# A change to a kernel

A Trainium2 kernel in Tile. Each change is traced through the code before it is run; then its result is given, and at the end why.

## The inputs

From the reference program:

~~~python
D_MODEL = 1024
BATCH = 1
SEQ = 2048
DEPTH = 1
DEC_BATCH = 8
DEC_SEQ = 16
PAST_LEN = 2048
CHUNK = 64
D_A = 1024
D_B = 1024
GMLP_CHUNK = 128
A_GROUPS = 8
A_GROUP_DIM = D_A // A_GROUPS
CONV_WIDTH = 31
CONV_HIST = CONV_WIDTH - 1
EPS = 1e-6
SPLITS = (D_A, 2 * D_A, 3 * D_A, 3 * D_A + D_B, 3 * D_A + 2 * D_B, 3 * D_A + 3 * D_B, 3 * D_A + 3 * D_B + D_MODEL)
IN_COLS = 3 * D_A + 3 * D_B + 2 * D_MODEL
kernel_name = 'streaming_gmlp_conformer_hybrid'
_first_inputs = setup_inputs
_narrow_inputs = setup_inputs
~~~

The reference program's inputs, by name, type and shape:

~~~text
x_prompt: float32 [1, 2048, 1024]
x_sample: float32 [8, 16, 1024]
state_conv: float32 [1, 8, 30, 1024]
c_prompt: float32 [1, 1024]
c_sample: float32 [8, 1024]
w_ada: float32 [1, 1024, 3072]
b_ada: float32 [1, 3072]
norm_g: float32 [1, 1024]
w_in: float32 [1, 1024, 8192]
b_in: float32 [1, 8192]
ln_v_g: float32 [1, 1024]
ln_v_b: float32 [1, 1024]
w_spatial: float32 [1, 8, 128, 128]
b_spatial: float32 [1, 8, 128]
conv_w: float32 [1, 31, 1024]
conv_b: float32 [1, 1024]
ln_c_g: float32 [1, 1024]
ln_c_b: float32 [1, 1024]
w_o_a: float32 [1, 1024, 1024]
w_o_b: float32 [1, 1024, 1024]
w_out: float32 [1, 1024, 1024]
final_g: float32 [1024]
~~~

## The kernel

This version passes the check below. Parts that the changes do not touch are left out, as marked.

~~~python
import heapq
from contextlib import ExitStack
import concourse.bass as bass
import concourse.tile as tile
from concourse import mybir
from concourse._compat import with_exitstack
from concourse.masks import make_identity
F32 = mybir.dt.float32
F32R = mybir.dt.float32r
AF = mybir.ActivationFunctionType
ALU = mybir.AluOpType
PSUM = bass.MemoryType.PSUM
P = 128
D = 1024
KC = D // P
NS = 8
LS = 16
SAMPLE = NS * LS
SEQ = 2048
TAPS = 31
HIST = TAPS - 1
# ... lines 22 to 27 stand in the diff
ADA = [(-3, False, False), (-0.5, True, True), (0.5, False, True), (1.5, False, False)]
XD = -6
# ... lines 30 to 38 stand in the diff
GROUPS = [(0, 768, 0), (0, 768, 768), (SAMPLE, 512, 1536)]
VC = 256
class Val:
    def __init__(self, plan, tag, shape, dt, name):
        self.plan, self.tag, self.shape, self.dt, self.name = plan, tag, shape, dt, name
        self.t = None
        self.uses = 0
        self.free_at = 0.0
        self.parts = {}
    def __getitem__(self, key):
        return self.t[key]
    def part(self, key):
        if key not in self.parts:
            self.parts[key] = Part(self)
        return self.parts[key]
# ... lines 54 to 58 left out
class Op:
    __slots__ = ("eng", "cost", "fn", "vals", "due", "nb", "step", "func", "n_deps", "users",
                 "ready", "seq", "lat")
class Plan:
# ... lines 63 to 77 left out
    def op(self, eng, cost, fn, reads=(), writes=(), due=0.0, nb=-1, step=None, func=None,
           commute=False, lat=0.0):
        o = Op()
        o.eng, o.cost, o.fn, o.due, o.nb, o.step, o.func = eng, cost, fn, due, nb, step, func
        o.lat = lat
        o.users, o.ready, o.seq = [], 0.0, len(self.ops)
        deps = set()
        vals = set()
        for x in reads:
            p = x if isinstance(x, Part) else x.part(None)
            vals.add(p.val)
            deps.update(p.writers)
            p.readers.append(o)
        for x in writes:
            p = x if isinstance(x, Part) else x.part(None)
            vals.add(p.val)
            if commute and p.commuting and not p.readers:
                p.writers.append(o)
                continue
            deps.update(p.readers)
            deps.update(p.writers)
            p.writers, p.readers, p.commuting = [o], [], commute
        deps.discard(o)
        for d in deps:
            d.users.append(o)
        o.n_deps = len(deps)
        o.vals = list(vals)
        for v in vals:
            v.uses += 1
        self.ops.append(o)
        return o
    def run(self):
# ... lines 110 to 122 left out
        at = 0
# ... lines 124 to 207 left out
def c_dve(n):
    return n / 960.0 + 0.13
def c_dve2(n):
    return n / 1920.0 + 0.13
def c_act(n, fixed=0.15):
    return n / 1200.0 + fixed
# ... lines 214 to 216 left out
def encoder_kernel(ctx: ExitStack, tc: tile.TileContext, xT, hist0, cT, w_ada, w_cols, w_v,
# ... lines 218 to 228 left out
    stp = ctx.enter_context(tc.tile_pool(name="st", bufs=2, space=PSUM))
# ... lines 230 to 242 left out
    def kd(shape, name):
        v = plan.val(None, shape, F32, name)
        v.t = drp.tile(shape, F32, name=name)
        v.uses = 1 << 30
        return v
    uid = [0]
    def slot(name, dt=F32):
        uid[0] += 1
        return plan.val("u", [P, UW], dt, f"{name}_{uid[0]}")
# ... lines 252 to 268 left out
    vec = kv([P, 15 * 8 + 24], "vec")
# ... lines 270 to 276 left out
    V_NORM, V_BIN, V_LVG, V_LVB, V_CB, V_LCG, V_LCB, V_FG, V_ADA = 0, 8, 72, 80, 88, 96, 104, 112, 120
    def col(base, j):
        return vec.t[:, base + j:base + j + 1]
    def dma(out_fn, in_ap, writes, nbytes, due=0.0, nb=-1, reads=(), extra=0.0):
        return op("sp", nbytes / 340e3 + extra, lambda: nc.sync.dma_start(out=out_fn(), in_=in_ap),
                  writes=writes, reads=reads, due=due, nb=nb, lat=2.0)
    def store(out_ap, in_fn, reads, nbytes, due):
        return op("sp", nbytes / 340e3, lambda: nc.sync.dma_start(out=out_ap, in_=in_fn()),
                  reads=reads, due=due, lat=2.0)
    step_no = [0]
    def new_step():
        step_no[0] += 1
        return step_no[0]
    dma(lambda: cin.t, cT, [cin], 36 * 1024, due=-9)
    dma(lambda: vec.t, vecs, [vec], 64 * 1024, due=-9)
    op("dve", 0.15, lambda: nc.vector.tensor_scalar(
        vec.t[:, V_ADA + 8:V_ADA + 16], vec.t[:, V_ADA + 8:V_ADA + 16], 1.0, None, op0=ALU.add),
       reads=[vec], writes=[vec], due=-9)
    op("pool", 0.5, lambda: make_identity(nc, ident.t), writes=[ident])
    op("dve", 0.1, lambda: nc.vector.tensor_tensor(fold.t, ident.t[:, :9], ident.t[:, 9:18], op=ALU.add),
       reads=[ident], writes=[fold], due=-9)
    op("pool", 0.3, lambda: nc.gpsimd.memset(ones.t, 1.0), writes=[ones])
    op("act", 0.3, lambda: nc.scalar.activation(ones_r.t, ones.t, AF.Copy), reads=[ones], writes=[ones_r],
       due=-6)
    op("pool", 0.2, lambda: nc.gpsimd.memset(half.t, -0.5), writes=[half])
    op("act", 0.3, lambda: nc.scalar.activation(cin.t, cin.t, AF.Silu), reads=[cin], writes=[cin],
       due=-9, func="silu")
    op("dve", 0.2, lambda: nc.vector.tensor_copy(cr.t[:, :, :9], cin.t), reads=[cin], writes=[cr], due=-9)
    op("dve", 0.2, lambda: nc.vector.tensor_tensor(
        cr.t[:, :, 9:], cin.t, cr.t[:, :, :9].bitcast(F32), op=ALU.subtract), reads=[cin, cr], writes=[cr], due=-9)
    def unit(name):
        uid[0] += 1
        return plan.val("ws", [P, D], F32R, f"{name}{uid[0]}")
    def raw(name):
        uid[0] += 1
        return plan.val("wr", [P, D], F32, f"{name}{uid[0]}")
# ... lines 313 to 321 stand in the diff
        def view(v):
            return v.t[:, :n].rearrange("p (a b) -> p a b", a=shape[0])
        dma(lambda: view(wr), src, [wr], n * P * 4, due=due - 2)
        halved(wr, lambda: wr.t[:, :n], wh, lambda: wh.t[:, :n], wl, lambda: wl.t[:, :n], n, due - 0.8)
        return wh, wl, view
    HB = D // 2
    kept = {}
    def weight_pair(wi, gi, due):
        us = [unit(f"w{i}") for i in range(7)]
        if wi in kept:
            store_ = kept[wi]
            for i, u in enumerate(us):
                op("sp", D * 512 / 340e3, lambda i=i, u=u: nc.sync.dma_start(
                    out=u.t.bitcast(F32), in_=store_.t[:, i, :]), reads=[store_.part(i)], writes=[u],
                   due=due - 2.5 + 0.25 * i, lat=2.0)
            return us
        r1, r2, ss = raw("ra"), raw("rb"), raw("rs")
        for r, i in ((r1, wi), (r2, wi + 1)):
            dma(lambda r=r: r.t, w_cols[i], [r], D * 512, due=due - 3)
        def tt(o, oh, a, ah, b, bh, sign, d):
            op("dve", c_dve(HB), lambda: nc.vector.tensor_tensor(
                o.t[:, oh * HB:oh * HB + HB], a.t[:, ah * HB:ah * HB + HB], b.t[:, bh * HB:bh * HB + HB],
                op=ALU.add if sign > 0 else ALU.subtract), reads=[a, b], writes=[o], due=d)
        d = due - 1.3
        halved(r1, lambda: r1.t, us[0], lambda: us[0].t, us[1], lambda: us[1].t, D, d)
        tt(ss, 1, r2, 0, r2, 1, 1, d)
        tt(ss, 0, ss, 1, r1, 0, -1, d + 0.1)
        halved(ss, lambda: ss.t, us[2], lambda: us[2].t, us[3], lambda: us[3].t, D, d + 0.3)
        tt(r2, 0, r1, 0, r2, 0, -1, d + 0.4)
# ... lines 351 to 361 stand in the diff
        for i, u in enumerate(us):
            op("sp", D * 512 / 340e3, lambda i=i, u=u: nc.sync.dma_start(
                out=store_.t[:, i, :], in_=u.t.bitcast(F32)), reads=[u], writes=[store_.part(i)],
               due=due + 0.25 * i, lat=2.0)
        return us
    AW = 256
    def ada(name, q, at, due, whole):
        ps = bank(f"ada{name}{q}")
# ... lines 370 to 376 stand in the diff
                        nc.tensor.matmul(ps.t[:9, :AW], cin.t[:, k, :], w.t[:, z * AW:(z + 1) * AW],
                                         start=(k == 0), stop=(k == KC - 1))
                op("pe", len(ks) * 0.43, mm4, reads=[w, cin], writes=[ps], due=due)
                continue
            wh, wl = slot("wah", F32R), slot("wal", F32R)
            op("act", c_act(m, 0.1), lambda w=w, wh=wh, m=m: nc.scalar.activation(
                wh.t[:, :m], w.t[:, :m], AF.Copy), reads=[w], writes=[wh], due=due)
            op("dve", c_dve(m), lambda w=w, wh=wh, wl=wl, m=m: nc.vector.tensor_tensor(
                wl.t[:, :m], w.t[:, :m], wh.t[:, :m].bitcast(F32), op=ALU.subtract),
               reads=[w, wh], writes=[wl], due=due)
            def mm(wh=wh, wl=wl, ks=ks):
                for z, k in enumerate(ks):
                    for i, x in enumerate((wh, wl)):
                        nc.tensor.matmul(ps.t[:18, :AW], cr.t[:, k, :], x.t[:, z * AW:(z + 1) * AW],
                                         start=(k == 0 and i == 0), stop=(k == KC - 1 and i == 1))
            op("pe", len(ks) * 0.22, mm, reads=[wh, wl, cr], writes=[ps], due=due)
        a = slot("ada")
        rows = 9 if whole else 18
        op("act", 0.35, lambda: nc.scalar.activation(a.t[:rows, :AW], ps.t[:rows, :AW], AF.Copy),
           reads=[ps], writes=[a], due=due)
        def tr():
            for i in range(2):
                nc.tensor.matmul(ps.t[:, AW + 9 * i:AW + 9 * i + 9], a.t[:rows, i * P:(i + 1) * P], fold.t[:rows, :],
# ... lines 400 to 402 left out
        for i in range(2):
            j = 2 * q + i
            if name == "scale":
                op("dve", 0.2, lambda i=i, j=j: nc.vector.tensor_scalar(
                    dst.t[:, j, :], ps.t[:, AW + 9 * i:AW + 9 * i + 9], col(V_ADA + 8, j), col(V_NORM, j),
# ... lines 408 to 421 left out
    def rstd(ps, nt, due, name, scale=1.0 / D):
# ... lines 423 to 430 left out
    def over_partitions(hi, lo, cuts, due, name, scale=1.0):
# ... lines 432 to 442 left out
    def spread(r, nt, cuts, due, name, direct=False):
# ... lines 444 to 468 left out
    def both(v):
        return [v.part(0), v.part(1)]
    def split(src, n, due, name):
        hi, lo = slot(f"{name}h", F32R), slot(f"{name}l", F32R)
# ... lines 473 to 478 left out
    def product(wi, acts, cuts, name):
        st = new_step()
        wh, wl, _ = weight(w_cols[wi].rearrange("p (k c) -> p k c", k=KC), (KC, P), st, name)
        ps = pair(name)
        state = {"n": 0}
        for k in range(KC):
            hi, lo = acts[k][:2]
            reads = acts[k][2] if len(acts[k]) > 2 else [hi, lo]
            def mm(k=k, hi=hi, lo=lo):
                first, last = state["n"] == 0, state["n"] == KC - 1
                state["n"] += 1
                ks = slice(k * P, (k + 1) * P)
                for i, (a, b) in enumerate(((wh, hi), (wh, lo), (wl, hi))):
                    for z, (c0, cw_) in enumerate(cuts):
                        nc.tensor.matmul(ps.t[:, z, :cw_], a.t[:, ks], b.t[:, c0:c0 + cw_],
                                         start=first and i == 0, stop=last and i == 2)
            op("pe", 3 * len(cuts) * c_mm(cuts[0][1]), mm, reads=[wh, wl, *reads], writes=[ps], due=st + k * 0.1,
               step=st, commute=True)
        return ps, st
    def p2(v, nh):
        return v.t[:, :2 * nh].rearrange("p (a b) -> p a b", a=2)
    def halves(n):
        return [(0, n // 2), (n // 2, n // 2)]
    def strassen(wi, bias, gi, hx, n, name, func=None, table=None, off=0):
        nh = n // 2
        st = new_step()
        st2 = new_step()
        x1h, x1l, x2h, x2l, x3h, x3l, x4 = weight_pair(wi, gi, st)
# ... lines 507 to 511 left out
        def prod(wn, xn, acc, part, first, step, due):
            wh, wl, ho, lo_ = W[wn]
            xs = [hx[xn, k] for k in range(4)]
            def mm():
                for k in range(4):
                    hi, lo, xo, _ = xs[k]
# ... lines 518 to 521 left out
            op("pe", 12 * c_mm(nh), mm, reads=[wh, wl] + [p for x in xs for p in x[3]], writes=[part],
               due=due, step=step)
        out = [slot(f"{name}{i}") for i in range(2)]
        def half(i, z):
            return out[i].t[:, off + z * nh:off + z * nh + nh]
        def snap(i, z, due, f=AF.Identity, t=None):
            op("act", c_act(nh, 0.28), lambda: nc.scalar.activation(half(i, z), B(), f, bias=col(bias, i)),
               reads=[bk, vec], writes=[out[i].part(z)], due=due, func=t)
# ... lines 530 to 537 left out
        op("dve", c_dve(nh), lambda: nc.vector.tensor_tensor(half(1, 1), C(), half(1, 1), op=ALU.add),
# ... lines 539 to 541 left out
        op("dve", c_dve(n), lambda: nc.vector.tensor_tensor(
            out[0].t[:, off:off + n].rearrange("p (a b) -> p a b", a=2), ac.t[:, :, :nh],
            out[0].t[:, off:off + n].rearrange("p (a b) -> p a b", a=2), op=ALU.add),
           reads=[pa, pc, *both(out[0])], writes=both(out[0]), due=st2 + 1)
        snap(1, 0, st2 + 1, func or AF.Identity, table)
        if func:
            op("act", c_act(nh), lambda: nc.scalar.activation(half(1, 1), half(1, 1), func),
               reads=[out[1].part(1)], writes=[out[1].part(1)], due=st2 + 1, func=table)
            op("act", c_act(n), lambda: nc.scalar.activation(
# ... lines 551 to 557 stand in the diff
           reads=parts_ or [v], writes=[a], due=due, lat=2.0)
    def get(x, j, n, due, nb):
        a, v = away[x, j], slot(f"{x}b")
        op("sp", n * 512 / 340e3, lambda: nc.sync.dma_start(out=v.t[:, :n], in_=a.t[:, :n]),
           reads=[a], writes=[v], due=due, nb=nb, lat=2.0)
        return v
    def segments(gi, b0, bn):
        ns, npr, p0 = GROUPS[gi]
        out = []
        if b0 < ns:
            out.append((0, b0, min(bn, ns - b0)))
        if b0 + bn > ns:
            a = max(b0, ns)
            out.append((a - b0, SAMPLE + p0 + a - ns, b0 + bn - a))
        return out
    def load_x(k, gi, b0, bn, due, nb):
        x = slot(f"x{k}")
        def go():
            for o, c, m in segments(gi, b0, bn):
                nc.sync.dma_start(out=x.t[:, o:o + m], in_=xT[k * P:(k + 1) * P, c:c + m])
        op("sp", bn * 512 / 340e3, go, writes=[x], due=due, nb=nb, lat=2.0)
        return x
    class H:
        def __init__(self, ns, n):
            self.n, self.nh = n, n // 2
            self.hi = [slot(f"h{k}h", F32R) for k in range(KC)]
            self.lo = [slot(f"h{k}l", F32R) for k in range(KC)]
            self.first = ["s", "pa"] if ns else ["pa"]
        def parts(self, k, halves_=(0, 1)):
            keys = (self.first if 0 in halves_ else []) + (["pb"] if 1 in halves_ else [])
            return [v.part(x) for v in (self.hi[k], self.lo[k]) for x in keys]
    def prepare(gi, due, nb, dr=None):
        ns, npr, _ = GROUPS[gi]
# ... lines 591 to 606 left out
        for k in range(KC):
            x = xs[k]
            dk = due + k * 0.1 if nb >= 0 else ADA[k // 2][0] + 0.05
            hi, lo = h.hi[k], h.lo[k]
# ... lines 611 to 638 left out
    def combined(h, due):
        n, nh = h.n, h.nh
        out, later = {}, []
        h3 = [[slot(f"t3{x}", F32R) for x in "hl"] for _ in range(2)]
        def two(o, oo, a, ao, b, bo, d):
            op("dve", c_dve(nh), lambda: nc.vector.tensor_tensor(
                o.t[:, oo:oo + nh], a.t[:, ao:ao + nh], b.t[:, bo:bo + nh], op=ALU.subtract),
               reads=[a, b], writes=[o], due=d)
        def parted(x, xo, m, hi, lo, o, hw, lw, d):
            op("act", c_act(m, 0.1), lambda: nc.scalar.activation(
                hi.t[:, o:o + m], x.t[:, xo:xo + m], AF.Copy), reads=[x], writes=[hw], due=d)
            op("dve", c_dve(m), lambda: nc.vector.tensor_tensor(
                lo.t[:, o:o + m], x.t[:, xo:xo + m], hi.t[:, o:o + m].bitcast(F32), op=ALU.subtract),
               reads=[x, hw], writes=[lw], due=d + 0.05)
        for k in range(4):
            d = due + k
            xa, xb = slot(f"ta{k}"), slot(f"tb{k}")
            for x, kk in ((xa, k), (xb, k + 4)):
                op("dve", c_dve(n), lambda x=x, kk=kk: nc.vector.tensor_tensor(
                    x.t[:, :n], h.hi[kk].t[:, :n].bitcast(F32), h.lo[kk].t[:, :n].bitcast(F32), op=ALU.add),
                   reads=h.parts(kk), writes=[x], due=d)
            two(xa, 0, xa, nh, xa, 0, d + 0.1)
            two(xa, nh, xb, nh, xa, nh, d + 0.2)
            two(xb, nh, xb, nh, xa, 0, d + 0.3)
            two(xb, 0, xb, 0, xb, nh, d + 0.4)
            h2 = [slot(f"t2{k}{x}", F32R) for x in "hl"]
            parted(xb, 0, n, h2[0], h2[1], 0, h2[0].part(None), h2[1].part(None), d + 0.5)
            a, b = h3[k // 2]
            z = k % 2
            parted(xa, nh, nh, a, b, z * nh, a.part(z), b.part(z), d + 0.6)
            later.append((k, xa))
            out["T4", k] = (*h2, 0, [h2[0], h2[1]])
            out["T2", k] = (*h2, nh, [h2[0], h2[1]])
            out["T3", k] = (a, b, z * nh, [a.part(z), b.part(z)])
            out["B11", k] = (h.hi[k], h.lo[k], 0, h.parts(k, (0,)))
            out["T1", k] = (h.hi[k], h.lo[k], nh, h.parts(k, (1,)))
            out["B21", k] = (h.hi[k + 4], h.lo[k + 4], 0, h.parts(k + 4, (0,)))
            out["B22", k] = (h.hi[k + 4], h.lo[k + 4], nh, h.parts(k + 4, (1,)))
        def place(d):
            for k, xa in later:
                parted(xa, 0, nh, h.hi[k], h.lo[k], nh, h.hi[k].part("pb"), h.lo[k].part("pb"), d + k * 0.1)
        return out, place
    W_U, W_GA, W_GLA, W_GLB, W_GB, W_MA, W_MB, W_OA, W_OB, W_OUT = (8 * i for i in range(10))
    B_U, B_GA, B_GLA, B_GLB, B_GB, B_MA, B_MB = (V_BIN + 8 * i for i in (0, 2, 3, 4, 5, 6, 7))
# ... lines 683 to 685 left out
    def mixing_setup():
# ... lines 687 to 692 left out
        for h in range(2):
# ... lines 694 to 697 left out
            for i in range(4):
                j = 4 * h + i
                op("dve", 0.27, lambda i=i, j=j, ps=ps: nc.vector.scalar_tensor_tensor(
                    mix.t[:, j, :], ps.t[:, i * P:(i + 1) * P], col(V_LVB, j), mix.t[:, j, :],
                    op0=ALU.mult, op1=ALU.add), reads=[ps, mix, vec], writes=[mix.part(j)], due=7)
    def sample_blocks(due):
        blocks = [slot("wmsA"), slot("wmsB")]
        for b, (j0, nj) in zip(blocks, ((0, 6), (6, 2))):
            op("pool", 1.0, lambda b=b, nj=nj: nc.gpsimd.memset(b.t[:, :nj * P], 0.0), writes=[b], due=due)
            for s in range(NS):
                op("sp", 0.2, lambda b=b, s=s, j0=j0, nj=nj: nc.sync.dma_start(
                    out=b.t[s * LS:(s + 1) * LS, :nj * P].rearrange("p (j q) -> p j q", q=P)[
                        :, :, s * LS:(s + 1) * LS],
                    in_=wsT[:LS, j0:j0 + nj, :LS]), reads=[b], writes=[b.part(s)], due=due, lat=2.0)
# ... lines 712 to 715 left out
    def group(gi, h, prep_next):
        ns, npr, p0 = GROUPS[gi]
        n = ns + npr
        nt, nh = n // P, n // 2
        last = gi == len(GROUPS) - 1
        cuts = halves(n)
        s0 = step_no[0]
        ssum = slot("dsum")
        goff = ns - HIST if ns else 0
# ... lines 725 to 731 stand in the diff
                   reads=[hist[gi - 1].part(j)] + ([gs.part("b")] if ns else []), writes=[g.part("h")],
                   due=sta + 2)
            op("act", 0.2, lambda: nc.scalar.activation(
                hist[gi].t[:, j, :], g.t[:, goff + npr:goff + npr + HIST], AF.Copy), reads=gb2,
               writes=[hist[gi].part(j)], due=sta + 3)
            put("g", j, g, npr + HIST, sta + 3, [g.part("h"), *gb2], goff)
            if ns:
                put("gs", j, gs, NS * SW, sta + 3, [gs.part("h"), gs.part("b")])
        def conv(j, at):
            g = get("g", j, npr + HIST, at - 0.5, int(at) - 3)
            if ns:
                gs = get("gs", j, NS * SW, at - 0.5, int(at) - 3)
                g3 = lambda: gs.t[:, :NS * SW].rearrange("p (s l) -> p s l", l=SW)
            dw = slot(f"dw{j}")
            op("act", c_act(npr, 0.28), lambda: nc.scalar.activation(
                dw.t[:, ns:n], g.t[:, :npr], AF.Identity, bias=col(V_CB, j), scale=cw.t[:, j, 0:1]),
               reads=[g, cw, vec], writes=[dw.part("p")], due=at)
            if ns:
                op("act", c_act(ns, 0.28), lambda: nc.scalar.activation(
                    dw.t[:, :ns].rearrange("p (s l) -> p s l", l=LS), g3()[:, :, :LS], AF.Identity,
                    bias=col(V_CB, j), scale=cw.t[:, j, 0:1]), reads=[gs, cw, vec],
                   writes=[dw.part("s")], due=at)
            for q in range(1, TAPS):
                d = at + CONV_LATE + q * CONV_RATE
                if ns:
                    op("dve", c_dve(ns), lambda q=q: nc.vector.scalar_tensor_tensor(
                        dw.t[:, :ns].rearrange("p (s l) -> p s l", l=LS), g3()[:, :, q:q + LS],
                        cw.t[:, j, q:q + 1], dw.t[:, :ns].rearrange("p (s l) -> p s l", l=LS),
                        op0=ALU.mult, op1=ALU.add), reads=[gs, cw], writes=[dw.part("s")], due=d)
                op("dve", c_dve(npr), lambda q=q: nc.vector.scalar_tensor_tensor(
                    dw.t[:, ns:n], g.t[:, q:q + npr], cw.t[:, j, q:q + 1], dw.t[:, ns:n],
                    op0=ALU.mult, op1=ALU.add), reads=[g, cw], writes=[dw.part("p")], due=d)
            dp = [dw.part("p"), dw.part("s")] if ns else [dw.part("p")]
            d = at + CONV_LATE + TAPS * CONV_RATE
            if j == 0:
                op("act", c_act(n), lambda: nc.scalar.activation(ssum.t[:, :n], dw.t[:, :n], AF.Copy),
                   reads=dp, writes=[ssum], due=at)
            else:
                op("dve", c_dve(n), lambda: nc.vector.tensor_tensor(
# ... lines 771 to 789 stand in the diff
            for i in range(2):
                j = 2 * q + i
                g, sig = gs_[i], sgs[i]
                gb2 = both(g)
                gsf = g3 = None
                if ns:
                    gs = slot(f"gs{j}")
                    gsf = [gs.part("h"), gs.part("b")]
                    def g3(gs=gs):
                        return gs.t[:, :NS * SW].rearrange("p (s l) -> p s l", l=SW)
                    dma(lambda gs=gs: gs.t[:, :NS * SW], hist0[j], gsf, P * NS * SW * 4, due=sta - 1)
                    op("dve", c_dve(ns), lambda g3=g3, g=g, sig=sig: nc.vector.tensor_tensor(
                        g3()[:, :, HIST:], g.t[:, :ns].rearrange("p (s l) -> p s l", l=LS),
                        sig.t[:, :ns].rearrange("p (s l) -> p s l", l=LS), op=ALU.mult),
                       reads=[*gb2, *both(sig)], writes=[gs.part("b")], due=sta + 1.5)
                    store(ncs[j], lambda gs=gs: gs.t[:, :NS * SW], gsf, P * NS * SW * 4, sta + 20)
                op("dve", c_dve(npr), lambda g=g, sig=sig: nc.vector.tensor_tensor(
# ... lines 807 to 818 stand in the diff
        dma(lambda: bvB.t[:, :256], bv_row[:, 768:].to_broadcast([P, 256]), [bvB], 256 * P * 4, due=step_no[0] + 4, nb=step_no[0] - 4)
        trips = [list(range(t, min(t + 3, nt))) for t in range(0, nt, 3)]
        stats = [small(f"vst{i}") for i in range((nt + 1) // 2)]
        vt = []
        for c in range(D // VC):
            c0 = c * VC
            ws_ = []
            for kb in range(2):
                src = w_v[kb * HB:(kb + 1) * HB, c0:c0 + VC].rearrange("(k p) c -> p k c", p=P)
                ws_.append(weight(src, (4, VC), step_no[0] + 1, "v"))
            row = []
            bsrc, boff = (bvB, 0) if c == 3 else (bvA, c0)
            for ti, ts in enumerate(trips):
                st = new_step()
                ps = pair(f"v{gi}_{c}_{ti}")
                m = len(ts)
                for i, t in enumerate(ts):
                    def mm(i=i, t=t, ps=ps, ws_=ws_):
                        o = ps.t.rearrange("p a b -> p (a b)")[:, i * VC:(i + 1) * VC]
                        sl = slice(t * P, (t + 1) * P)
                        for k in range(KC):
                            wh, wl, view = ws_[k // 4]
                            for z, (a, b) in enumerate(((h.hi[k], wh), (h.lo[k], wh), (h.hi[k], wl))):
                                nc.tensor.matmul(o, a.t[:, sl], view(b)[:, k % 4, :], start=k == 0 and z == 0,
                                                 stop=k == KC - 1 and z == 2, skip_group_check=True)
                    op("pe", 24 * c_mm(VC), mm, reads=[y for w in ws_ for y in w[:2]] + [
                        x for k in range(KC) for x in h.parts(k)], writes=[ps], due=st + i * 0.1, step=st)
                v = slot(f"v{c}{ti}")
# ... lines 847 to 874 left out
        op("dve", 0.15, lambda: nc.vector.tensor_scalar(rv.t[:, :nt], mvv(1), EPS, None, op0=ALU.add),
# ... lines 876 to 878 left out
        op("dve", 0.15, lambda: nc.vector.scalar_tensor_tensor(
            rv.t[:, 8:8 + nt], mvv(0), -1.0, rv.t[:, :nt], op0=ALU.mult, op1=ALU.mult),
           reads=[rv, *mvp], writes=[rv], due=dst_)
        for c in range(4):
            for ti, ts in enumerate(trips):
                v = vt[c][ti]
                for i, t in enumerate(ts):
                    op("act", c_act(VC, 0.28), lambda v=v, i=i, t=t: nc.scalar.activation(
                        v.t[:, i * VC:(i + 1) * VC], v.t[:, i * VC:(i + 1) * VC], AF.Identity,
                        bias=rv.t[:, 8 + t:9 + t], scale=rv.t[:, t:t + 1]), reads=[rv, v],
                       writes=[v.part(i)], due=dst_ + 0.5 + c)
        if ns:
            for c in range(4):
                v = vt[c][0]
                c0 = c * VC
                gb_, o_ = slot("lvg"), slot("vo")
                op("sp", 1.2, lambda gb_=gb_, c0=c0: nc.sync.dma_start(
                    out=gb_.t[:, :2 * VC].rearrange("p (a b) -> p a b", a=2),
                    in_=lnv_rows[:, c0:c0 + VC].unsqueeze(0).to_broadcast([P, 2, VC])),
                   writes=[gb_], due=dst_ + 4 + c, nb=s0 + 8, lat=2.0)
                op("dve", c_dve(VC), lambda v=v, gb_=gb_, o_=o_: nc.vector.tensor_tensor(
                    o_.t[:, :VC], v.t[:, :VC], gb_.t[:, :VC], op=ALU.mult), reads=[v.part(0), gb_],
                   writes=[o_], due=dst_ + 4 + c)
                op("dve", c_dve(VC), lambda gb_=gb_, o_=o_: nc.vector.tensor_tensor(
                    o_.t[:, :VC], o_.t[:, :VC], gb_.t[:, VC:2 * VC], op=ALU.add), reads=[o_, gb_],
                   writes=[o_], due=dst_ + 4 + c)
# ... lines 905 to 911 stand in the diff
            ps = pair(f"s{gi}_{j}")
            def mm():
                flat_ = ps.t.rearrange("p a b -> p (a b)")
                for t in range(nt):
                    v = vt[c][t // 3]
                    b = (t % 3) * VC + off
                    if ns and t == 0:
                        blk, jj = (blocks[0], j) if j < 6 else (blocks[1], j - 6)
                        rhs = blk.t[:, jj * P:(jj + 1) * P]
                    else:
                        rhs = wm.t[:, j, :]
                    nc.tensor.matmul(flat_[:, t * P:(t + 1) * P], v.t[:, b:b + P], rhs, start=True, stop=True)
            reads = [wm] + [vt[c][t // 3].part(t % 3) for t in range(nt)] + (blocks if ns else [])
            op("pe", nt * 0.217, mm, reads=reads, writes=[ps], due=st, step=st)
            r = slot(f"r{j}")
            flat = lambda: ps.t.rearrange("p a b -> p (a b)")
            if ns:
                op("dve", c_dve(ns), lambda: nc.vector.scalar_tensor_tensor(
                    r.t[:, :ns].rearrange("p (s l) -> p s l", l=LS),
                    flat()[:, :ns].rearrange("p (s l) -> p s l", l=LS), col(V_LVG, j),
                    mix.t[:, j, :LS].unsqueeze(1).to_broadcast([P, NS, LS]), op0=ALU.mult, op1=ALU.add),
                   reads=[ps, mix.part(j), vec], writes=[r], due=st + 1.5, commute=True)
            op("dve", c_dve(npr), lambda: nc.vector.scalar_tensor_tensor(
                r.t[:, ns:n].rearrange("p (t q) -> p t q", q=P),
# ... lines 936 to 952 stand in the diff
            for i in range(2):
# ... lines 954 to 971 stand in the diff
            gate_away(W_GB, B_GB, q, "gb", AF.Silu, "silu")
        sA = step_no[0]
        ya = [split(get("ya", k, n, sA - 2 + k * 0.1, sA - 3), n, sA - 0.5 + k * 0.1, f"ya{k}") for k in range(KC)]
        ma = []
        for j in range(KC):
            ps, st = product(W_OA + j, ya, cuts, f"oa{gi}_{j}")
            m = get("ma", j, n, st, st - 1)
            op("dve", c_dve(n), lambda m=m, ps=ps: nc.vector.tensor_tensor(
                p2(m, nh), ps.t[:, :, :nh], p2(m, nh), op=ALU.mult), reads=[ps, m],
               writes=[m], due=st + 1.5)
            ma.append(m)
        dl = sA + LN_DUE
        dws = [get("dw", j, n, dl + 1 + j * 0.1, s0 + 30) for j in range(KC)]
        dparts = [[d] for d in dws]
        mb_ = over_partitions(*split(ssum, n, dl, "dm"), cuts, dl + 1, "dm", 1.0 / D)
        qs = slot("dq")
        for j in range(KC):
            op("dve", c_dve(n), lambda j=j: nc.vector.tensor_tensor(
                dws[j].t[:, :n], dws[j].t[:, :n], mb_.t[:, :n], op=ALU.subtract),
               reads=both(mb_) + dparts[j], writes=dparts[j], due=dl + 2 + j * 0.1)
            sq = qs if j == 0 else slot("dsq")
            op("act", c_act(n), lambda j=j, sq=sq: nc.scalar.activation(
                sq.t[:, :n], dws[j].t[:, :n], AF.Square), reads=dparts[j], writes=[sq], due=dl + 2 + j * 0.1)
            if j:
                op("dve", c_dve(n), lambda sq=sq: nc.vector.tensor_tensor(
                    qs.t[:, :n], qs.t[:, :n], sq.t[:, :n], op=ALU.add), reads=[qs, sq], writes=[qs],
                   due=dl + 2 + j * 0.1)
        rd = spread(rstd(colsum(qs, nt, dl + 3, "dv"), nt, dl + 3, "dr"), nt, cuts, dl + 3, "dr")
        yb = []
        for j in range(KC):
            dw = dws[j]
# ... lines 1003 to 1025 left out
        for oc in ([(0, 384)], [(384, 256)]) if last else (cuts,):
            b0, bn = oc[0][0], sum(w for _, w in oc)
            bw = oc[0][1]
            ys, acc = [], slot("ysum")
            nsr = max(0, min(ns - b0, bn))
            for j in range(KC):
                ps, st = product(W_OUT + j, ms, oc, f"out{gi}_{b0}_{j}")
                x = load_x(j, gi, b0, bn, st, st - 1)
                gate = mods["gate"]
                if nsr:
                    op("dve", c_dve(ns), lambda j=j, ps=ps: nc.vector.tensor_tensor(
                        ps.t[:, 0, :ns].rearrange("p (s l) -> p s l", l=LS),
                        ps.t[:, 0, :ns].rearrange("p (s l) -> p s l", l=LS),
                        gate.t[:, j, 1:].unsqueeze(2).to_broadcast([P, NS, LS]), op=ALU.mult),
                       reads=[ps, gate.part(j)], writes=[ps], due=st + 1.4)
                    op("dve", c_dve(ns), lambda x=x, ps=ps: nc.vector.tensor_tensor(
                        x.t[:, :ns], ps.t[:, 0, :ns], x.t[:, :ns], op=ALU.add), reads=[ps, x],
                       writes=[x], due=st + 1.5)
                    op("dve", c_dve(bn - ns), lambda j=j, x=x, ps=ps, bn=bn: nc.vector.scalar_tensor_tensor(
                        x.t[:, ns:bn], ps.t[:, 0, ns:bn], gate.t[:, j, 0:1], x.t[:, ns:bn],
                        op0=ALU.mult, op1=ALU.add), reads=[ps, x, gate.part(j)], writes=[x], due=st + 1.5)
                else:
                    op("dve", c_dve(bn), lambda j=j, x=x, ps=ps, m=len(oc), bw=bw, bn=bn:
                       nc.vector.scalar_tensor_tensor(
                           x.t[:, :bn].rearrange("p (a b) -> p a b", a=m), ps.t[:, :m, :bw], gate.t[:, j, 0:1],
                           x.t[:, :bn].rearrange("p (a b) -> p a b", a=m), op0=ALU.mult, op1=ALU.add),
                       reads=[ps, x, gate.part(j)], writes=[x], due=st + 1.5)
                sq = acc if j == 0 else slot("ysq")
                op("act", c_act(bn), lambda x=x, sq=sq, bn=bn: nc.scalar.activation(
                    sq.t[:, :bn], x.t[:, :bn], AF.Square), reads=[x], writes=[sq], due=st + 2)
                if j:
                    op("dve", c_dve(bn), lambda sq=sq, acc=acc, bn=bn: nc.vector.tensor_tensor(
# ... lines 1058 to 1064 stand in the diff
            r = spread(rstd(colsum(acc, bt, df, "ys"), bt, df, "yr"), bt, local, df, "y", direct=end)
            for j in range(KC):
# ... lines 1067 to 1073 stand in the diff
                op("sp", bn * 512 / 340e3, out_y, reads=[y], due=df + 2, lat=2.0)
        if last:
            store(ncp, lambda: hist[gi].t, [hist[gi].part(j) for j in range(KC)], 120 * 1024, df)
        return nxt
    for q in range(4):
        due, scale_whole, shift_whole = ADA[q]
        ada("scale", q, 4 * q * D, due, scale_whole)
        ada("shift", q, (4 * q + 2) * D, due, shift_whole)
# ... lines 1082 to 1088 stand in the diff
                return None
            return prepare(gi + 1, due=s + PREP_DUE, nb=s + PREP_NB)
        h = group(gi, h, prep_next)
    plan.run()
def kernel(x_prompt, x_sample, state_conv, c_prompt, c_sample, w_ada, b_ada, norm_g,
           w_in, b_in, ln_v_g, ln_v_b, w_spatial, b_spatial, conv_w, conv_b,
           ln_c_g, ln_c_b, w_o_a, w_o_b, w_out, final_g):
    import numpy as np
    import concourse.bacc as bacc
    from concourse.bass_utils import run_bass_kernel_spmd
    def blocked(w):
        w = np.asarray(w)
        return w.reshape(KC, P, -1, P).transpose(2, 1, 0, 3).reshape(-1, P, D)
# ... lines 1102 to 1104 left out
    cols = np.concatenate([w_in0[:, :D], w_in0[:, 2 * D:]], axis=1)
    a4 = np.asarray(w_ada)[0].reshape(KC, P, 3, 4, 256)
    arrays = {
        "xT": np.concatenate([np.asarray(x_sample).reshape(SAMPLE, D), np.asarray(x_prompt)[0]], 0).T,
# ... lines 1109 to 1111 left out
        "w_ada": np.concatenate([a4[:, :, [1, 0]].transpose(1, 3, 2, 0, 4).reshape(P, -1),
                                 a4[:, :, 2].transpose(1, 2, 0, 3).reshape(P, -1)], 1),
        "w_cols": np.concatenate([blocked(cols)] + [blocked(np.asarray(w)[0]) for w in (w_o_a, w_o_b, w_out)], 0),
        "w_v": w_in0[:, D:2 * D],
# ... lines 1116 to 1143 left out
~~~

## The check

Each version is built for the chip and then run in the instruction-level simulator with its race detector on. The run must end, and the outputs must be finite and agree with the reference within bounds. A version can fail by a data race, a semaphore race, a deadlock, NaN or inf, wrong values, a read of memory that it has not written, or a refusal by the build. The simulator fills memory that was never written with NaN and refuses most reads of bytes that still belong to an earlier tile. Tile gives a tile its slot at its first write; tiles of one tag take their slots in the order in which the code first writes them, while other ready work may be reordered; a deadlock over slots is found when the kernel is built. The race detector takes semaphore waits and drains, with what follows from them, as order. Queue order serves between TensorE's matmuls and transposes, except in the row-tile case below; on another engine it does not order a compute instruction's write after an earlier compute instruction's read, whatever the distance. It also counts as data races, when nothing orders them, two engines on one PSUM bank and 32-partition quadrant, reads included; two matmuls from different row tiles of one tiling mode into one bank and quadrant; and two Pool instructions in which different Q7 cores both read or both write the same 16 partitions, the cores being counted from each operand's start partition. A wait on an engine's compute instruction covers its earlier compute instructions. Most reads of SBUF or PSUM bytes last written under another tensor's name are refused, padding included.

## Change 1, to the kernel above

~~~diff
--- before.py
+++ after.py
@@ -22,6 +22,8 @@
 EPS = 1e-6
 SW = HIST + LS
 UW = 800
+C_ADD = 1.2
+L_ADD = 3.8
 NSLOT = 47
 NRAW = 5
 NUNIT = 9
@@ -30,9 +32,9 @@
 DR = -2.8
 CONV_RATE = 0.08
 CONV_LATE = 4
-CONV_FROM = (2, 12, 30)
-CONV_STEP = (7, 6.3, 4.2)
-GATE_AT = 5
+CONV_FROM = 14
+CONV_STEP = 6
+GATE_AT = 36
 LN_DUE = 0
 PREP_DUE = 14
 PREP_NB = 1
@@ -313,9 +315,10 @@
     def halved(src, src_ap, hi, hi_ap, lo, lo_ap, n, due):
         op("act", c_act(n, 0.1), lambda: nc.scalar.activation(hi_ap(), src_ap(), AF.Copy),
            reads=[src], writes=[hi], due=due)
-        op("dve", c_dve(n), lambda: nc.vector.tensor_tensor(
-            lo_ap(), src_ap(), hi_ap().bitcast(F32), op=ALU.subtract),
-           reads=[src, hi], writes=[lo], due=due + 0.1)
+        op("act", c_act(n, 0.1), lambda: nc.scalar.activation(lo_ap(), hi_ap().bitcast(F32), AF.Copy, scale=-1.0),
+           reads=[hi], writes=[lo], due=due + 0.05)
+        op("pool", C_ADD, lambda: nc.gpsimd.dma_start(out=lo_ap().bitcast(F32), in_=src_ap(), accum_op=ALU.add),
+           reads=[src], writes=[lo], due=due + 0.1, lat=L_ADD)
     def weight(src, shape, due, name):
         n = shape[0] * shape[1]
         wr, wh, wl = raw("wr"), unit("wh"), unit("wl")
@@ -351,11 +354,7 @@
         halved(r2, lambda: r2.t, us[4], lambda: us[4].t, us[5], lambda: us[5].t, D, d + 0.7)
         tt(r1, 1, r1, 1, ss, 0, -1, d + 0.8)
         x4 = us[6]
-        op("act", c_act(HB, 0.1), lambda: nc.scalar.activation(x4.t[:, :HB], r1.t[:, HB:], AF.Copy),
-           reads=[r1], writes=[x4], due=d + 1.1)
-        op("dve", c_dve(HB), lambda: nc.vector.tensor_tensor(
-            x4.t[:, HB:], r1.t[:, HB:], x4.t[:, :HB].bitcast(F32), op=ALU.subtract),
-           reads=[r1, x4], writes=[x4], due=d + 1.2)
+        halved(r1, lambda: r1.t[:, HB:], x4.part(0), lambda: x4.t[:, :HB], x4.part(1), lambda: x4.t[:, HB:], HB, d + 1.1)
         if gi + 1 == len(GROUPS):
             return us
         store_ = kept[wi] = kd([P, 7, D], f"kept{wi}")
@@ -370,7 +369,8 @@
         for ks in (range(0, 3), range(3, 6), range(6, 8)):
             m = len(ks) * AW
             w = slot("wa")
-            dma(lambda w=w, m=m: w.t[:, :m], w_ada[:, at + ks[0] * AW:at + ks[0] * AW + m], [w], m * P * 4, due=due)
+            dma(lambda w=w, m=m: w.t[:, :m], w_ada[:, at + ks[0] * AW:at + ks[0] * AW + m], [w], m * P * 4, due=due,
+                nb=due - 2 if name == "gate" else -1)
             if whole:
                 def mm4(w=w, ks=ks):
                     for z, k in enumerate(ks):
@@ -551,7 +551,7 @@
                 out[0].t[:, off:off + n], out[0].t[:, off:off + n], func),
                reads=both(out[0]), writes=both(out[0]), due=st2 + 1.1, func=table)
         return out, st2
-    away = {(x, j): kd([P, UW], f"away_{x}{j}") for x in ("ya", "ma", "gb", "mb", "dw", "g", "gs") for j in range(KC)}
+    away = {(x, j): kd([P, UW], f"away_{x}{j}") for x in ("ya", "ma", "gb", "mb", "dw", "g", "gs", "r") for j in range(KC)}
     def put(x, j, v, n, due, parts_=None, off=0):
         a = away[x, j]
         op("sp", n * 512 / 340e3, lambda: nc.sync.dma_start(out=a.t[:, :n], in_=v.t[:, off:off + n]),
@@ -725,7 +725,7 @@
         def conv_rows(j, g, gs, sta):
             gb2 = both(g)
             if gi == 0:
-                op("pool", 0.2, lambda: nc.gpsimd.memset(g.t[:, :HIST], 0.0), writes=[g.part("h")], due=sta + 2)
+                op("pool", 0.2, lambda: nc.gpsimd.memset(g.t[:, :HIST], 0.0), writes=[g.part("h")], due=sta + 2, nb=sta - 1)
             else:
                 op("act", 0.2, lambda: nc.scalar.activation(
                     g.t[:, goff:goff + HIST], hist[gi - 1].t[:, j, :], AF.Copy),
@@ -771,19 +771,6 @@
                     ssum.t[:, :n], ssum.t[:, :n], dw.t[:, :n], op=ALU.add),
                    reads=[ssum, *dp], writes=[ssum], due=d)
             put("dw", j, dw, n, d, dp)
-        def glu_plain(j):
-            psb, stb = product(W_GLB + j, hall, cuts, f"glb{gi}_{j}")
-            sig = slot(f"sg{j}")
-            op("act", c_act(n), lambda: nc.scalar.activation(
-                p2(sig, nh), psb.t[:, :, :nh], AF.Sigmoid, bias=col(B_GLB, j)), reads=[psb, vec], writes=[sig],
-               due=stb + 1.5, func="sigmoid")
-            psa, sta = product(W_GLA + j, hall, cuts, f"gla{gi}_{j}")
-            g = slot(f"g{j}")
-            op("dve", c_dve(n), lambda: nc.vector.scalar_tensor_tensor(
-                g.t[:, HIST:HIST + n].rearrange("p (a b) -> p a b", a=2), psa.t[:, :, :nh],
-                col(B_GLA, j), p2(sig, nh), op0=ALU.add, op1=ALU.mult),
-               reads=[psa, sig, vec], writes=both(g), due=sta + 1.5)
-            conv_rows(j, g, None, sta)
         def glu(q):
             sgs, _ = block(W_GLB, B_GLB, q, "glb", AF.Sigmoid, "sigmoid")
             gs_, sta = block(W_GLA, B_GLA, q, "gla", off=0 if ns else HIST)
@@ -807,12 +794,7 @@
                     g.t[:, goff + HIST:goff + HIST + npr], g.t[:, goff + HIST:goff + HIST + npr],
                     sig.t[:, ns:n], op=ALU.mult), reads=[*gb2, *both(sig)], writes=gb2, due=sta + 1.5)
                 conv_rows(j, g, gs if ns else None, sta)
-        if gi == 0:
-            hall = [(h.hi[k], h.lo[k], h.parts(k)) for k in range(KC)]
-            for j in range(KC):
-                glu_plain(j)
-                conv(j, s0 + CONV_FROM[gi] + CONV_STEP[gi] * j)
-        hx, place = combined(h, step_no[0] + (4 if gi == 0 else 1))
+        hx, place = combined(h, step_no[0] + 1)
         blocks = sample_blocks(step_no[0] + 2) if ns else None
         bvA, bvB = slot("bvA"), slot("bvB")
         dma(lambda: bvA.t[:, :768], bv_row[:, 0:768].to_broadcast([P, 768]), [bvA], 768 * P * 4, due=step_no[0] - 0.5, nb=step_no[0] - 4)
@@ -905,7 +887,6 @@
                 store(vout[:, c0:c0 + VC], lambda o_=o_: o_.t[:, :VC], [o_], VC * 512, dst_ + 5 + c)
         def block(base, bias, q, name, func=None, table=None, off=0):
             return strassen(base + 2 * q, bias + 2 * q, gi, hx, n, f"{name}{q}", func, table, off)
-        prods = [None] * KC
         def mixed(j):
             st = new_step()
             c, off = j // 2, (j % 2) * P
@@ -936,17 +917,12 @@
                 flat()[:, ns:n].rearrange("p (t q) -> p t q", q=P), col(V_LVG, j),
                 mix.t[:, j, :].unsqueeze(1).to_broadcast([P, npr // P, P]), op0=ALU.mult, op1=ALU.add),
                reads=[ps, mix.part(j), vec], writes=[r], due=st + 1.5, commute=True)
-            pr = prods[j]
-            op("dve", c_dve(n), lambda: nc.vector.tensor_tensor(
-                pr.t[:, :n], pr.t[:, :n], r.t[:, :n], op=ALU.mult), reads=[*both(pr), r], writes=both(pr), due=st + 2)
-            put("ya", j, pr, n, st + 2.5, both(pr))
-        def glus():
-            for q in range(4):
-                glu(q)
-                for j in (2 * q, 2 * q + 1):
-                    conv(j, s0 + CONV_FROM[gi] + CONV_STEP[gi] * j)
-        if gi == 1:
-            glus()
+            put("r", j, r, n, st + 2)
+        for q in range(4):
+            glu(q)
+            for j in (2 * q, 2 * q + 1):
+                conv(j, s0 + CONV_FROM + CONV_STEP * j)
+                mixed(j)
         for q in range(4):
             gu, _ = block(W_U, B_U, q, "u", AF.Gelu_apprx_tanh, "gelu")
             sg, stg = block(W_GA, B_GA, q, "ga", AF.Silu, "silu")
@@ -954,18 +930,15 @@
                 op("dve", c_dve(n), lambda a=gu[i], b=sg[i]: nc.vector.tensor_tensor(
                     a.t[:, :n], a.t[:, :n], b.t[:, :n], op=ALU.mult), reads=both(gu[i]) + both(sg[i]),
                    writes=both(gu[i]), due=stg + 2)
-                prods[2 * q + i] = gu[i]
-            if q:
-                mixed(2 * q - 2)
-                mixed(2 * q - 1)
+                r = get("r", 2 * q + i, n, stg - 1, stg - 3)
+                op("dve", c_dve(n), lambda a=gu[i], r=r: nc.vector.tensor_tensor(
+                    a.t[:, :n], a.t[:, :n], r.t[:, :n], op=ALU.mult), reads=[*both(gu[i]), r],
+                   writes=both(gu[i]), due=stg + 2.2)
+                put("ya", 2 * q + i, gu[i], n, stg + 2.5, both(gu[i]))
         def gate_away(base, bias, q, x, func, table):
             o, st = block(base, bias, q, x, func, table)
             for i in range(2):
                 put(x, 2 * q + i, o[i], n, st + 2.5, both(o[i]))
-        mixed(KC - 2)
-        mixed(KC - 1)
-        if gi == 2:
-            glus()
         for q in range(4):
             gate_away(W_MA, B_MA, q, "ma", AF.Sigmoid, "sigmoid")
             gate_away(W_MB, B_MB, q, "mb", AF.Sigmoid, "sigmoid")
@@ -1058,7 +1031,7 @@
                         acc.t[:, :bn], acc.t[:, :bn], sq.t[:, :bn], op=ALU.add), reads=[acc, sq], writes=[acc],
                        due=st + 2)
                 ys.append(x)
-            df = step_no[0] + 3
+            df = step_no[0] + (3 if last else 0.6)
             bt = bn // P
             local = [(c - b0, w) for c, w in oc]
             end = last and b0 + bn == n
@@ -1067,7 +1040,7 @@
                 y = ys[j]
                 op("dve", c_dve(bn), lambda y=y, j=j, r=r, bn=bn: nc.vector.scalar_tensor_tensor(
                     y.t[:, :bn], y.t[:, :bn], col(V_FG, j), r.t[:, :bn], op0=ALU.mult, op1=ALU.mult),
-                   reads=[y, vec] + [r.part(i) for i in range(len(oc))], writes=[y], due=df + (1 if b0 + bn == n else 4))
+                   reads=[y, vec] + [r.part(i) for i in range(len(oc))], writes=[y], due=df + (4 if last and b0 + bn < n else 1))
                 def out_y(y=y, j=j, b0=b0, bn=bn):
                     for o, c, m in segments(gi, b0, bn):
                         nc.sync.dma_start(out=yT[j * P:(j + 1) * P, c:c + m], in_=y.t[:, o:o + m])
@@ -1082,7 +1055,7 @@
     h = prepare(0, due=0, nb=-1, dr=DR)
     mixing_setup()
     for q in range(4):
-        ada("gate", q, (16 + 2 * q) * D, GATE_AT + q, False)
+        ada("gate", q, (16 + 2 * q) * D, GATE_AT + 4 * q, False)
     for gi in range(len(GROUPS)):
         def prep_next(s, gi=gi):
             if gi + 1 == len(GROUPS):
~~~

### Trace

1. The hunks in order.
 - New `C_ADD`, `L_ADD`: cost figures only.
 - `CONV_FROM`, `CONV_STEP`: now single scalars; `GATE_AT`: 5 becomes 36; all used in due and `nb` values.
 - `halved`: `lo` becomes an ACT write of -hi, then a Pool-queue accumulate DMA from `src`.
 - `x4` in `weight_pair`: now made by `halved` on `x4.part(0)` and `x4.part(1)`, tag "ws".
 - `ada`: loads for "gate" get an `nb`.
 - `away`: gains eight "r" DRAM tiles.
 - `conv_rows`: the memset gains an `nb`.
 - `glu_plain` and `hall`: removed; `combined` gets a new due.
 - `mixed`: stores `r` to DRAM; `glu`, `conv`, `mixed` run in one loop for every group.
 - U/GA loop: fetches `r` back and multiplies.
 - Tail: due values of the output norm and of the gate.

2. Constants. `conv(j, s0 + CONV_FROM + CONV_STEP * j)` gives s0+14 for j=0, s0+32 for j=3, s0+56 for j=7. No printed use indexes them by `gi` any more. Gate dues are 36, 40, 44, 48. These alter priority and `nb` bounds, not bytes.

3. Is the new `halved` legal? ACT reads `hi` as F32 in SBUF, scales by -1 and writes `lo`. The DMA has F32 on both sides, `lo_ap().bitcast(F32)` and `src_ap()`, so nothing is cast. The Trainium skill's DMA page ties accumulate to SWDGE, and `nc.gpsimd` is that queue. Legal.

4. Is its value right? `hi` was already rounded to F32R, so -hi is representable there, and adding `src` gives src-hi. The stored sum is not rounded again through an F32R write. The stored low part is about 2^-12 of `src` or less, so dropping its own tail costs a second-order amount. `weight_pair` already fills F32R units by DMA through `bitcast(F32)` in the kept path. The value closes.

5. Can the accumulate race with the ACT write of the same bytes? The same DMA page warns that an accumulating DMA reads its destination and writes it later, unprotected. Here the ACT op has `writes=[lo]` and the Pool op has `writes=[lo]`, so the plan emits ACT first. Tile then puts a semaphore on the overlap, and a later reader of `lo` waits for the DMA's completion. Nothing else touches `lo` meanwhile if the plan puts readers after it. For `weight` the key is the whole unit `wl`, and readers name `wl`: closed.

6. The same question for `x4`. The call passes `x4.part(0)` for hi and `x4.part(1)` for lo. In `op`, `p = x if isinstance(x, Part) else x.part(None)`, so the three writes are filed as follows: ACT Copy into part 0, ACT -hi into part 1, Pool DMA into part 1. `part(None)` gets no writer from them. `part` makes a separate `Part(self)` per key, and the dependency lookup takes only `deps.update(p.writers)` of the one Part named.

7. Who reads `x4`? First trip, gi=0, wi not in `kept`: the loop `for i, u in enumerate(us)` has at i=6 `reads=[u], writes=[store_.part(i)]`, with u = x4. This resolves to `x4.part(None)`, whose `writers` list is empty. `store_.part(6)` is new, so its lists are empty too. The op gets `n_deps = 0`. For i=0..5 the units were written under `us[i]` itself, so those stores have real dependencies. The seventh alone has none.

8. Is there another line that joins the parts? `combined` passes `h2[0].part(None)` explicitly where the reader later names `h2[0]`. Other users of parts name `both(...)` or each key. Between the new `halved` call and `return us` no join is printed. Before the change both `x4` ops had `writes=[x4]`, the key the store reads; the hunk removes that link.

9. Can a later due save the order? The store has due+1.5 and `nb=-1`; the last x4 writer has d+1.2 = due-0.1. The body of `run` is left out, so its choice is not shown. The printed code does suggest that `due` is not a gate for this store: `get` and `load_x` carry a separate `nb`, and this diff adds `nb=sta-1` to a memset that otherwise has no operation to wait for. The x4 store has no such bound and is ready from the start. Raw loads are limited to `NRAW = 5` slots, and each pair needs three, so the SP queue meets blocked loads after one pair and part of the next. A ready store of an untouched unit can then be taken. Meanwhile the x4 writers sit behind two loads and the chain of `tt` ops.

10. What the early store does: it emits `dma_start(out=store_.t[:, 6, :], in_=u.t.bitcast(F32))` before any instruction has written that unit. Tile orders by emission, so it sees a read with no earlier write. The 1024 columns are never-written bytes or an older unit's bytes in one of the 9 "ws" slots. The same holds for each new wi in group 0.

11. `prod` for x4. The `W` table is left out; if it names `x4` plainly, its matmuls lose the same link. They still wait on `xs` and on accumulator parts, so this is a possible second fault, not the first.

12. `r` through DRAM. `put("r", j, r, n, st + 2)` reads `[r]`, and both DVE writers have `writes=[r]` with `commute=True`; both stand in `p.writers`, so the store waits for both. `get("r", 2*q+i, ...)` reads `a` under the same key. The next group's `put` waits for the earlier `get` through `readers`. Width is at most 768 of `UW` 800. Closed.

13. The unified loop. For gi=0 `ns` is 0, so `off=HIST`, and g spans 30+768=798 columns, within 800. The memset covers columns 0..29 under part "h", and `conv_rows` stores with `[g.part("h"), *gb2]`. Closed. `mixed` now runs before U/GA but after `vt`, `rv` and `blocks` are made, and no longer needs `prods`.

14. Forecast. The accumulate DMA, the `r` round trip and the loop close. The x4 store is left without any dependency on its writers and is free to go first, so a read of a unit before its first write is expected. It depends on the unseen scheduler, so some chance remains that priorities keep the order.

Verdict before the run: it reads memory that it has not written, or goes out of bounds (chance of passing: 27 in 100).

### Result

The version read memory that it had not written, or went out of bounds.

~~~text
RuntimeError: Attempt to read data for sbuf tensor w6231_1389 (id: 191) accessed memory that's potentially conflicting with
  - wl215_1049 (line 184, id: 175)
~~~

## Trying a fix

Steps 6 to 10 found it: `w6231` is `us[6]`, hence `x4`, with `uid` 231, and `wl215` is the older "ws" unit whose bytes it meets. A repair must file all three writes under `x4` itself, which also serves `prod`, where both operands likely name `x4`.

~~~diff
--- before.py
+++ after.py
@@ -355,5 +355,5 @@
         tt(r1, 1, r1, 1, ss, 0, -1, d + 0.8)
         x4 = us[6]
-        halved(r1, lambda: r1.t[:, HB:], x4.part(0), lambda: x4.t[:, :HB], x4.part(1), lambda: x4.t[:, HB:], HB, d + 1.1)
+        halved(r1, lambda: r1.t[:, HB:], x4, lambda: x4.t[:, :HB], x4, lambda: x4.t[:, HB:], HB, d + 1.1)
         if gi + 1 == len(GROUPS):
             return us
~~~

With one key, the ACT copy, the ACT negation and the accumulate DMA form a chain, and the store and every matmul that names `x4` follow the DMA. `deps.discard(o)` keeps the negation from depending on itself. No tile or byte is added. The order of first writes in the 9 "ws" slots does change, so a slot deadlock is possible, and the reordered loop of later groups may hide a second fault. Both seem less likely than a pass. Chance of passing: 80 in 100.

The patched version passed the check.

The pass confirms that one key for the three writes is enough for this check; the patched version was not run on a chip. The patch cures the fault. The order it adds is needed by the copy that reads both halves, and the accumulate DMA stays. The try guessed that `prod` names `x4` for both operands, since `W` is left out. That a repair "must" file the writes under `x4` is too strong: the readers could name both parts instead. For the seventh unit that means the copy's `reads=[u]`, and also the matmuls in `prod` if `W` names `x4` plainly; the load in the kept path, which has `writes=[u]`, would then need a key in common with those matmuls.

## Why change 1 failed

The rule is the code's: `deps.update(p.writers)` looks at one key only, and the key that a plain `x4` stands for inherits nothing from keys 0 and 1. The refusal of bytes of another tensor is the checker's. Before the change both writers had `writes=[x4]`, the key that the copy to DRAM reads.

A chip would be harmed as well (not run): a copy that goes before the writes would put stale bytes into `kept`, and later groups load them as weights. A matmul that goes before them would multiply by stale bytes.

The trace in hindsight. The forecast was right. Steps 6 and 7 decided it. The figures recount: d+1.1+0.1 = d+1.2 = due-0.1 against the copy's due+1.5, and 30+768 = 798 within 800.

Step 8's "Other users of parts name `both(...)` or each key" is too broad: the loads in `sample_blocks` have `writes=[b.part(s)]`, while `mixed` reads `blocks` under the whole key, and any join of the two would stand in the left-out lines 712 to 715.

Step 9 rested on the left-out body of `run`; the result settles that a reader of the seventh unit went before all the bytes it reads were written. The message does not name the reading instruction: the copy is the likely one, as it has no dependency at all, but a matmul is not excluded. Step 10 left open never-written or older bytes; the message shows an older unit's. Step 4's "about 2^-12" is a guess with no printed support. Step 11's possible second fault depends on the unprinted `W`; in the patched version all `x4` writes are under the whole key, so a matmul that names `x4` plainly has its link.

To carry over. When a change moves writes to part keys in a hand-made dependency plan, check that every later reader or writer of those bytes names the same keys or follows an operation that joins them, since here the whole-value key is just another key and inherits no writers.
